# Double-buffering the T1 weight-sum quarter in the seven-product pair loop, with its loads, accumulating DMAs and landing semaphores rearranged

A Trainium2 kernel in raw Bass, reviewed for correctness before it was run.

## The reference

~~~python
import math
import jax
import jax.numpy as jnp
from jax import lax
import numpy as np
D_MODEL = 1024
BATCH = 1
SEQ = 128
DEPTH = 2
DEC_BATCH = 1
DEC_SEQ = 512
PAST_LEN = 128
GRID_W = 64
D_A = D_MODEL
FOURIER_GROUPS = 4
FOURIER_GROUP_DIM = D_A // FOURIER_GROUPS
D_B = D_MODEL
CONV_K = 3
FC_IN = 2 * D_A + 4 * D_B
SSD_EXPAND = 2
SSD_D_INNER = SSD_EXPAND * D_MODEL
SSD_HEAD_DIM = 64
SSD_HEADS = SSD_D_INNER // SSD_HEAD_DIM
SSD_GROUPS = 8
SSD_D_STATE = 128
SSD_CONV_DIM = SSD_D_INNER + 2 * SSD_GROUPS * SSD_D_STATE
SSD_IN = SSD_D_INNER + SSD_CONV_DIM + 2 * SSD_HEADS
CHUNK = 128
EPS = 1e-6
kernel_name = "hybrid_fourier_shortconv_ssd_diffusion_step"
def rmsnorm(x, g):
    xf = x.astype(jnp.float32)
    y = xf * lax.rsqrt(jnp.mean(xf * xf, axis=-1, keepdims=True) + EPS)
    return (y * g.astype(jnp.float32)).astype(x.dtype)
def dwconv3(u, w, rows, row_len):
    bsz, L, C = u.shape
    ug = u.reshape(bsz, rows, row_len, C)
    up = jnp.pad(ug, ((0, 0), (0, 0), (1, 1), (0, 0)))
    y = up[:, :, :-2] * w[0] + up[:, :, 1:-1] * w[1] + up[:, :, 2:] * w[2]
    return y.reshape(bsz, L, C)
def fc_mixer(h, w_in, conv_w, w_out, rows, row_len):
    bsz, L, _ = h.shape
    proj = h @ w_in
    u_a, z_a, b_b, c_b, v_b, z_b = jnp.split(proj, 6, axis=-1)
    ua = u_a.astype(jnp.float32).reshape(bsz, L, FOURIER_GROUPS, FOURIER_GROUP_DIM)
    y_a = jnp.fft.fftn(ua, axes=(1, 3), norm="ortho").real.reshape(bsz, L, D_A).astype(h.dtype)
    y_a = y_a * jax.nn.silu(z_a)
    y_b = b_b * dwconv3(c_b * v_b, conv_w, rows, row_len)
    y_b = y_b * jax.nn.silu(z_b)
    return jnp.concatenate([y_a, y_b], axis=-1) @ w_out
def ssd_scan(x, dt, a, b_in, c_in, h0):
    bsz, L, H, P = x.shape
    G, N = b_in.shape[2], b_in.shape[3]
    R = H // G
    nc = L // CHUNK
    xd = (x * dt[..., None]).reshape(bsz, nc, CHUNK, G, R, P)
    la_cum = jnp.cumsum((dt * a).reshape(bsz, nc, CHUNK, G, R), axis=2)
    bc = b_in.reshape(bsz, nc, CHUNK, G, N)
    cc = c_in.reshape(bsz, nc, CHUNK, G, N)
    causal = jnp.tril(jnp.ones((CHUNK, CHUNK), dtype=bool))[None, None, :, :, None, None]
    seg = la_cum[:, :, :, None] - la_cum[:, :, None, :]
    decay = jnp.exp(jnp.where(causal, seg, -jnp.inf))
    cb = jnp.einsum('bclgn,bcsgn->bclsg', cc, bc)
    y_diag = jnp.einsum('bclsgr,bcsgrp->bclgrp', decay * cb[..., None], xd)
    decay_to_end = jnp.exp(la_cum[:, :, -1:] - la_cum)
    st = jnp.einsum('bclgn,bclgr,bclgrp->bcgrpn', bc, decay_to_end, xd)
    chunk_decay = jnp.exp(la_cum[:, :, -1])
    def step(hc, inp):
        st_c, dec_c = inp
        return hc * dec_c[..., None, None] + st_c, hc
    h_final, h_in = lax.scan(step, h0.reshape(bsz, G, R, P, N),
                             (jnp.swapaxes(st, 0, 1), jnp.swapaxes(chunk_decay, 0, 1)))
    h_in = jnp.swapaxes(h_in, 0, 1)
    y_off = jnp.einsum('bclgn,bcgrpn,bclgr->bclgrp', cc, h_in, jnp.exp(la_cum))
    y = (y_diag + y_off).reshape(bsz, L, H, P)
    return y, h_final.reshape(bsz, H, P, N)
def ssd_mixer(h, w_in, conv_w, conv_b, dt_bias, a_log, d_skip, norm_g, w_out, h0_f, h0_b):
    bsz, L, _ = h.shape
    proj = h @ w_in
    z = proj[..., :SSD_D_INNER]
    xbc = proj[..., SSD_D_INNER:SSD_D_INNER + SSD_CONV_DIM]
    dt_raw = proj[..., SSD_D_INNER + SSD_CONV_DIM:]
    xbc = jax.nn.silu(dwconv3(xbc, conv_w, 1, L) + conv_b).astype(jnp.float32)
    xs = xbc[..., :SSD_D_INNER].reshape(bsz, L, SSD_HEADS, SSD_HEAD_DIM)
    bs = xbc[..., SSD_D_INNER:SSD_D_INNER + SSD_GROUPS * SSD_D_STATE].reshape(bsz, L, SSD_GROUPS, SSD_D_STATE)
    cs = xbc[..., SSD_D_INNER + SSD_GROUPS * SSD_D_STATE:].reshape(bsz, L, SSD_GROUPS, SSD_D_STATE)
    dt = jax.nn.softplus(dt_raw.astype(jnp.float32).reshape(bsz, L, 2, SSD_HEADS)
                         + dt_bias.astype(jnp.float32))
    a = -jnp.exp(a_log.astype(jnp.float32))
    y_f, hf = ssd_scan(xs, dt[:, :, 0], a[0], bs, cs, h0_f.astype(jnp.float32))
    flip = lambda t: jnp.flip(t, axis=1)
    y_b, hb = ssd_scan(flip(xs), flip(dt[:, :, 1]), a[1], flip(bs), flip(cs), h0_b.astype(jnp.float32))
    y = y_f + flip(y_b) + d_skip.astype(jnp.float32)[:, None] * xs
    y = y.reshape(bsz, L, SSD_D_INNER) * jax.nn.silu(z.astype(jnp.float32))
    yg = y.reshape(bsz, L, SSD_GROUPS, SSD_D_INNER // SSD_GROUPS)
    yg = yg * lax.rsqrt(jnp.mean(yg * yg, axis=-1, keepdims=True) + EPS)
    y = yg.reshape(bsz, L, SSD_D_INNER) * norm_g.astype(jnp.float32)
    return y.astype(h.dtype) @ w_out, hf.astype(h.dtype), hb.astype(h.dtype)
def trunk(x, cond, rows, row_len, h0, w_mod, b_mod, norm_g, fc_w_in, fc_conv_w, fc_w_out,
          ssd_w_in, ssd_conv_w, ssd_conv_b, ssd_dt_bias, ssd_a_log, ssd_d, ssd_norm_g,
          ssd_w_out, final_norm_g):
    cond_act = jax.nn.silu(cond)
    states = []
    for layer in range(DEPTH):
        shift, scale, gate = jnp.split(cond_act @ w_mod[layer] + b_mod[layer], 3, axis=-1)
        hm = rmsnorm(x, norm_g[layer]) * (1 + scale[:, None]) + shift[:, None]
        i = layer // 2
        if layer % 2 == 0:
            out = fc_mixer(hm, fc_w_in[i], fc_conv_w[i], fc_w_out[i], rows, row_len)
        else:
            out, hf, hb = ssd_mixer(hm, ssd_w_in[i], ssd_conv_w[i], ssd_conv_b[i], ssd_dt_bias[i],
                                    ssd_a_log[i], ssd_d[i], ssd_norm_g[i], ssd_w_out[i],
                                    h0[:, i, 0], h0[:, i, 1])
            states.append(jnp.stack([hf, hb], axis=1))
        x = x + gate[:, None] * out
    return rmsnorm(x, final_norm_g), jnp.stack(states, axis=1)
def setup_inputs(seed: int = 0) -> dict:
    key = jax.random.key(seed)
    ks = jax.random.split(key, 24)
    nrm = lambda k, shape, s: jax.random.normal(k, shape, jnp.float32) * s
    ne = (DEPTH + 1) // 2
    no = DEPTH // 2
    dt0 = jnp.exp(jax.random.uniform(ks[14], (no, 2, SSD_HEADS), jnp.float32,
                                     minval=math.log(1e-3), maxval=math.log(1e-1)))
    return {
        "x_prompt": nrm(ks[0], (BATCH, SEQ, D_MODEL), 1.0),
        "x_sample": nrm(ks[1], (DEC_BATCH, DEC_SEQ, D_MODEL), 1.0),
        "state_ssm": nrm(ks[2], (DEC_BATCH, no, 2, SSD_HEADS, SSD_HEAD_DIM, SSD_D_STATE), 0.3),
        "c": nrm(ks[3], (DEC_BATCH, D_MODEL), 1.0),
        "c_ctx": nrm(ks[4], (D_MODEL,), 1.0),
        "w_mod": nrm(ks[5], (DEPTH, D_MODEL, 3 * D_MODEL), D_MODEL ** -0.5),
        "b_mod": nrm(ks[6], (DEPTH, 3 * D_MODEL), 0.02),
        "norm_g": 1.0 + nrm(ks[7], (DEPTH, D_MODEL), 0.02),
        "fc_w_in": nrm(ks[8], (ne, D_MODEL, FC_IN), D_MODEL ** -0.5),
        "fc_conv_w": nrm(ks[9], (ne, CONV_K, D_B), CONV_K ** -0.5),
        "fc_w_out": nrm(ks[10], (ne, D_A + D_B, D_MODEL), (D_A + D_B) ** -0.5),
        "ssd_w_in": nrm(ks[11], (no, D_MODEL, SSD_IN), D_MODEL ** -0.5),
        "ssd_conv_w": nrm(ks[12], (no, CONV_K, SSD_CONV_DIM), CONV_K ** -0.5),
        "ssd_conv_b": nrm(ks[13], (no, SSD_CONV_DIM), 0.02),
        "ssd_dt_bias": dt0 + jnp.log(-jnp.expm1(-dt0)),
        "ssd_a_log": jnp.log(jax.random.uniform(ks[15], (no, 2, SSD_HEADS), jnp.float32, minval=1.0, maxval=16.0)),
        "ssd_d": 1.0 + nrm(ks[16], (no, SSD_HEADS), 0.1),
        "ssd_norm_g": 1.0 + nrm(ks[17], (no, SSD_D_INNER), 0.02),
        "ssd_w_out": nrm(ks[18], (no, SSD_D_INNER, D_MODEL), SSD_D_INNER ** -0.5),
        "final_norm_g": 1.0 + nrm(ks[19], (D_MODEL,), 0.02),
    }
def reference(x_prompt, x_sample, state_ssm, c, c_ctx, w_mod, b_mod, norm_g, fc_w_in, fc_conv_w,
              fc_w_out, ssd_w_in, ssd_conv_w, ssd_conv_b, ssd_dt_bias, ssd_a_log, ssd_d,
              ssd_norm_g, ssd_w_out, final_norm_g):
    params = (w_mod, b_mod, norm_g, fc_w_in, fc_conv_w, fc_w_out, ssd_w_in, ssd_conv_w,
              ssd_conv_b, ssd_dt_bias, ssd_a_log, ssd_d, ssd_norm_g, ssd_w_out, final_norm_g)
    h0_ctx = jnp.zeros((x_prompt.shape[0],) + state_ssm.shape[1:], x_prompt.dtype)
    y_prompt, new_state_ssm = trunk(x_prompt, c_ctx[None, :], 1, x_prompt.shape[1], h0_ctx, *params)
    rows = x_sample.shape[1] // GRID_W
    y_sample, _ = trunk(x_sample, c, rows, GRID_W, state_ssm, *params)
    return (y_prompt, y_sample, new_state_ssm)
_drawn_inputs = setup_inputs
def setup_inputs(seed=0):
    import zlib
    import numpy as np
    out = dict(_drawn_inputs(seed))
    spreads = {}
    factors = {'ssd_d': 4.353, 'ssd_norm_g': 6.856, 'final_norm_g': 2.801}
    for name, (base, spread) in spreads.items():
        noise = np.random.default_rng([zlib.crc32(name.encode()), seed]).standard_normal(out[name].shape)
        drawn = base * np.exp(spread * noise) if base else spread * noise
        out[name] = jnp.asarray(drawn.astype(out[name].dtype))
    for name, factor in factors.items():
        out[name] = (out[name] * factor).astype(out[name].dtype)
    return out
~~~

## The kernel before

This version passed the check below.

Parts that the change does not touch are left out, as marked.

~~~python
from contextlib import ExitStack
import concourse.bass as bass
from concourse import mybir
F32 = mybir.dt.float32
F32R = mybir.dt.float32r
ALU = mybir.AluOpType
ACT = mybir.ActivationFunctionType
P = 128
D = 1024
KT = D // P
LAT, CTX = 512, 128
TOK = LAT + CTX
NT = TOK // P
SEGS = ((0, LAT), (LAT, TOK))
HALF = TOK // 2
FC_IN = 6 * D
UNIT = 1024
RING = 4
EPS = 1e-6
N_PLAIN = 4
PAIRS = range(2, 24)
PARTS = 7
N_OUT = 16
OUT0 = 160
IN1 = OUT0 + N_OUT
G = 8
UPG = 6
OUT1 = IN1 + G * UPG
UNITS = OUT1 + N_OUT
SKIPPED = OUT0 // 4 - 1
HEADS = 32
DI = 2048
SSD_IN = 6208
# ... lines 34 to 41 left out
def build_step(nc, A, outs):
    y_prompt, y_sample, new_state = outs
    mod_scr = nc.dram_tensor("mod_scr", (4, 2, D), F32, kind="Internal").ap()
    x1_scr = nc.dram_tensor("x1_scr", (P, NT * D), F32, kind="Internal").ap()
    l_scr = nc.dram_tensor("l_scr", (64, TOK), F32, kind="Internal").ap()
    y_scr = nc.dram_tensor("y_scr", (P, 16, TOK), F32, kind="Internal").ap()
# ... lines 48 to 52 left out
    with ctx:
        def sb(name, shape, dt=F32):
            return ctx.enter_context(nc.sbuf_tensor(name, shape, dt))
        def sem(name):
            return ctx.enter_context(nc.semaphore(name))
        PS = ctx.enter_context(nc.psum_tensor("PS", [P, 8, 512], F32))
# ... lines 59 to 80 left out
        with nc.sbuf_tensor("under", [P, 20480], F32), nc.sbuf_tensor("s_ops", [P, 5120], F32R) as s_ops:
            pass
        NBIG = 26500
# ... lines 84 to 109 left out
        HG = 129
# ... lines 111 to 115 left out
        ab = carve(5120 + 8 * TOK + 2304, 5, 4, P)
        d02_sb = carve(0, 2 * HG)
        e01 = carve(512, 2, 256)
        cv_c = carve(0, 2, TOK)
        cv = carve(1280, 2, TOK)
        cc = carve(2560, 2, TOK)
        sz_b = carve(3840, 2, TOK)
        mod_row = carve(25600, 512)
        bias_rows = carve(19456, D)
        gate0 = carve(20480, 2, D)
        gtmp0 = carve(22528, 2, 512)
        xn1 = carve(5120, 2, D)
        xT1 = carve(5120 + 2048, KT, TOK)
        gtmp = carve(25100, 2, 512)
        fin_g = carve(17408, D)
        sq_junk = carve(15360, 2, D)
        dtw_raw = carve(24000, KT, 64)
        flat = lambda v: v.rearrange("p a b -> p (a b)")
        qhi = [flat(w_hi[:, :, :])[:, 512 * r:512 * r + 512] for r in range(PARTS)]
        qlo = [flat(w_lo[:, :, :])[:, 512 * r:512 * r + 512] for r in range(PARTS)]
        qraw = [flat(raw_w[:, :, :])[:, 512 * r:512 * r + 512] for r in range(PARTS)]
        b22_raw = (qraw[6], flat(raw_w[:, :, :])[:, 3584:4096])
        u2 = carve(26112, HALF)
        by_kt = lambda v: v.rearrange("p (k n) -> p k n", k=4)
        S1raw, S3raw, S2raw = carve(5120, 4, HALF), carve(6400, 4, HALF), carve(7680, 4, HALF)
        S1 = (by_kt(s_ops[:, 0:1280]), by_kt(s_ops[:, 1280:2560]))
        S3 = (by_kt(s_ops[:, 2560:3840]), by_kt(s_ops[:, 3840:5120]))
        S2 = (by_kt(flat(y_hi[:, :, :])), by_kt(flat(y_lo[:, :, :])))
        S4 = (h_hi[:, 0:4, HALF:TOK], h_lo[:, 0:4, HALF:TOK])
        S4raw = xT0[:, 0:4, HALF:TOK]
        at = [0]
        def take(*dims):
            n = 1
            for d in dims:
                n *= d
            v = carve(at[0], *dims)
            at[0] += n
            return v
        cvx = take(3, TOK)
        cvC = take(2, TOK)
        th = take(TOK)
        zth = take(2, 256)
        xb = take(NT, 384)
# ... lines 159 to 178 left out
        GTW = 206
        GT = take(G, GTW)
        CPG = take(G, 16)
# ... lines 182 to 208 left out
            sem("acc_step"), sem("red_ready"), sem("row_copied"), sem("row_stored"), sem("bias_landed"))
        x_back, gate_landed = sem("x_back"), sem("gate_landed")
        yh_done, yl_done, y_even_used = sem("yh_done"), sem("yl_done"), sem("y_even_used")
        out_ready, out_evac, x_updated = sem("out_ready"), sem("out_evac"), sem("x_updated")
        p3_landed, stored = sem("p3_landed"), sem("stored")
        dtm_done, w_full, cbj_done, cbd_done, dx_step, dx_done = (
            sem("dtm_done"), sem("w_full"), sem("cbj_done"), sem("cbd_done"), sem("dx_step"), sem("dx_done"))
        cpg_ready, cp0_ready, dt_rows = sem("cpg_ready"), sem("cp0_ready"), sem("dt_rows")
        (dtw_landed, tot_copied, bc_landed, dtw_hi, dtw_lo, dtp_ready, cum_ready, tab_dve, tab_act, tables_ready) = (sem(n) for n in (
            "dtw_landed", "tot_copied", "bc_landed", "dtw_hi", "dtw_lo", "dtp_ready", "cum_ready", "tab_dve", "tab_act", "tables_ready"))
        (proj_free, z_ready, zth_done, cen_done, tap_step, th_done, conv_done, grp_done) = (sem(n) for n in (
            "proj_free", "z_ready", "zth_done", "cen_done", "tap_step", "th_done", "conv_done", "grp_done"))
        (tr_ready, tok_done, h0_landed, h_T, hs0_done, cb_ready, cbc_done, xw_done, st_ready, st_done, hd_done) = (sem(n) for n in (
            "tr_ready", "tok_done", "h0_landed", "h_T", "hs0_done", "cb_ready", "cbc_done", "xw_done", "st_ready", "st_done", "hd_done"))
        (sc_ready, sc_done, small_stored, m_done, exp_done, g_done, y_ready, t_done, pool_step, u_done, a_step, gz_done) = (sem(n) for n in (
            "sc_ready", "sc_done", "small_stored", "m_done", "exp_done", "g_done", "y_ready", "t_done", "pool_step", "u_done", "a_step", "gz_done"))
        (sqy_done, msy_done, ry_done, yn_done, ytr_ready, yt_done, fg_landed, fin_done) = (sem(n) for n in (
            "sqy_done", "msy_done", "ry_done", "yn_done", "ytr_ready", "yt_done", "fg_landed", "fin_done"))
        y_stored = [sem(f"y_stored{i}") for i in range(2)]
        lfb_landed = [sem(f"lfb_landed{i}") for i in range(2)]
        half_landed = [sem(f"half_landed{k}") for k in range(2)]
        t1_summed, t3_summed, t_landed, v_sums = sem("t1_summed"), sem("t3_summed"), sem("t_landed"), sem("v_sums")
        s_done, s_hi = sem("s_done"), sem("s_hi")
        modw_landed = [sem(f"modw_landed{t}") for t in range(2)]
        p1_copied, combined, gates_done = sem("p1_copied"), sem("combined"), sem("gates_done")
        conv_mult, centered = sem("conv_mult"), sem("centered")
        block = ctx.enter_context(nc.Block())
        def pair_base(n):
            return N_PLAIN + PARTS * (n - 2)
        def split_hi(act, u, slot):
            act.wait_ge(landed[slot], 16 * (u // RING + 1 - (SKIPPED if u >= OUT0 else 0)) if isinstance(u, int) else u[1])
            un = u if isinstance(u, int) else u[0]
            if isinstance(u, int) and OUT0 <= u < OUT0 + RING:
                act.wait_ge(unit_used, pair_base(23) + min(2 * (u - OUT0) + 2, PARTS))
            elif not isinstance(u, int) or u >= RING:
                act.wait_ge(unit_used, un - (RING - 1))
            act.activation(w_hi[:, slot, :], raw_w[:, slot, :], ACT.Copy).then_inc(hi_ready, 1)
        def split_lo(dve, u, slot):
            un = u if isinstance(u, int) else u[0]
            dve.wait_ge(hi_ready, un + 1)
            dve.tensor_tensor(w_lo[:, slot, :], raw_w[:, slot, :], w_hi[:, slot, :].bitcast(F32),
                              ALU.subtract).then_inc(lo_ready, 1)
        def pair_view(pair):
            return PS[:, 2 * pair:2 * pair + 2, 0:HALF]
        def halves(v):
            return v.rearrange("p (s n) -> p s n", s=2)
        def h_wait(eng, layer, kt):
            eng.wait_ge(h_odd_ready if kt % 2 else h_ready, KT // 2 * layer + kt // 2 + 1)
        def channel_tile(pe, slot, pair):
            for kt in range(KT):
                ws = slice(kt * P, (kt + 1) * P)
# ... lines 260 to 264 left out
        def norm_act(act):
            junk = carve(20480, D)
            for t in range(NT + 2):
# ... lines 268 to 272 left out
                if t >= 2:
                    act.wait_ge(xt_ready, t - 1)
                    b = 2 * (t % 2)
                    act.activation(xT0[:, :, (t - 2) * P:(t - 1) * P],
                                   PS[:, b:b + 2, :].rearrange("p b (k n) -> p (b k) n", n=P),
                                   ACT.Copy).then_inc(xt_done, 1)
        def norm_pool(pool, layer):
            for t in range(NT):
# ... lines 281 to 310 left out
        def h_dve(dve, c):
# ... lines 312 to 314 left out
            for k in range(4 * c, 4 * c + 4):
# ... lines 316 to 318 left out
                if k % 2:
                    dve.wait_ge(hh_done, k)
                    dve.tensor_tensor(h_lo[:, k - 1, :], xT0[:, k - 1, :], h_hi[:, k - 1, :].bitcast(F32), ALU.subtract).then_inc(h_ready, 1)
        def h_pool(pool):
            for k in range(1, KT, 2):
                pool.wait_ge(hh_done, k + 1)
                pool.tensor_tensor(h_lo[:, k, :], xT0[:, k, :], h_hi[:, k, :].bitcast(F32), ALU.subtract).then_inc(h_odd_ready, 1)
        def h_act(act, k):
            act.wait_ge(v_done, 2 * (k + 1))
            act.activation(h_hi[:, k, :], xT0[:, k, :], ACT.Copy).then_inc(hh_done, 1)
        RING_STEPS = (list(range(8)) + list(range(16, 24)), list(range(8, 16)) + list(range(24, 32)))
        SPLITS = (list(range(24)), RING_STEPS[1])
        SPLIT_BASE = (0, len(SPLITS[0]))
        TAIL = (range(8, 16), range(0, 8))
# ... lines 333 to 349 left out
        def out_slot_wait(eng, layer, q):
# ... lines 351 to 354 left out
            if r < 2:
                if layer == 0:
                    eng.wait_ge(unit_used, pair_base(23) + 2)
                return
            last = RING_STEPS[layer][r - 2]
# ... lines 360 to 363 left out
        def y_split_act(act, layer, q):
# ... lines 365 to 368 left out
            out_slot_wait(act, layer, q)
            act.activation(out_split_dst(layer, q)[0], out_src(layer, q), ACT.Copy).then_inc(yh_done, 1)
        def y_split_dve(dve, layer, q):
            dve.wait_ge(yh_done, SPLIT_BASE[layer] + SPLITS[layer].index(q) + 1)
            hi, lo = out_split_dst(layer, q)
            dve.tensor_tensor(lo, out_src(layer, q), hi.bitcast(F32), ALU.subtract).then_inc(yl_done, 1)
        def out_next_unit(eng, split, u):
            if u + RING < UNITS:
# ... lines 377 to 403 left out
        OUT_TILES = {2: 22, 4: 23, 9: 24, 10: 25, 11: 26, 12: 27, 13: 28, 14: 29, 15: 30, 16: 31}
# ... lines 405 to 488 left out
        TPAIR = (2, 4, 2, 4, 6)
# ... lines 490 to 594 left out
        def early_sp(sp, j):
            if j == 4:
                for v in (6, 7):
                    sp.wait_ge(lo_ready, OUT1 + v - 3)
                    out_load(sp, 1, v)
                for r in range(2):
# ... lines 601 to 612 left out
        def early_act(act, k):
            act.wait_ge(y_back[k // 2], 16)
            act.activation(h_hi[:, k, :], h_lo[:, k, :].bitcast(F32), ACT.Copy).then_inc(eh_done, 1)
        def early_dve(dve, k):
            dve.wait_ge(eh_done, k + 1)
            dve.tensor_tensor(h_lo[:, k, :], h_lo[:, k, :].bitcast(F32), h_hi[:, k, :].bitcast(F32), ALU.subtract).then_inc(el_done, 1)
        def early_pe(pe, k):
            if k == 0:
                pe.wait_ge(proj_free, 9 * G)
            if k % 2 == 0:
                pe.wait_ge(lo_ready, OUT1 + k // 2 + 1)
            pe.wait_ge(el_done, k + 1)
            for t in range(4):
# ... lines 626 to 644 left out
        def mod_copy_act(act, c):
            act.wait_ge(wm_used, c + 1)
            act.activation(mod_sb, PS[:, 6:8, :], ACT.Copy).then_inc(mod_copied, 1)
        def unit_part_pe(pe, u, kts):
            if kts[0] == 0:
                pe.wait_ge(lo_ready, u + 1)
            for kt in kts:
                if u == 0:
# ... lines 653 to 688 left out
        PAIR_COLS = {n: pair_cols(n) for n in PAIRS}
        H0, H1 = slice(0, HALF), slice(HALF, TOK)
        B11, T2, B21, T3, T1, T4, B22 = range(PARTS)
        BANK = (0, 1, 2, 3, 0, 1, 2)
# ... lines 693 to 704 left out
        def part_pe(pe, n, r):
            pe.wait_ge(lo_ready, pair_base(n) + r + 1)
            for kt in range(4):
                ws = slice(kt * P, (kt + 1) * P)
                hh, hl = token_part(r, kt)
                for j, (w, h) in enumerate(((qhi[r], hh), (qhi[r], hl), (qlo[r], hh))):
                    mm = pe.matmul(PS[:, BANK[r], 0:HALF], w[:, ws], h, start=(kt == 0 and j == 0), stop=(kt == 3 and j == 2))
            mm.then_inc(unit_used, 3 if (n, r) == (23, B22) else 1)
        def pair_pe(pe, n):
            if n == 7:
# ... lines 715 to 735 left out
            pe.wait_ge(p1_copied, n - 1)
            part_pe(pe, n, T1)
            pe.wait_ge(combined, sums(n, U2))
            part_pe(pe, n, T4)
            pe.wait_ge(combined, sums(n, C11))
            if n == 2:
                pe.wait_ge(s_done, 8)
            part_pe(pe, n, B22)
        def quarter_wait(eng, n, q):
            eng.wait_ge(half_landed[q % 2], (16, 32)[q % 2] * (n - 1))
        def part_hi(act, n, r):
            if n == 2:
                act.wait_ge(unit_used, r // 2 + 1)
            else:
                act.wait_ge(unit_used, pair_base(n - 1) + r + 1)
            if r in (B11, B21, B22):
                quarter_wait(act, n, {B11: 0, B21: 1, B22: 3}[r])
            elif r in (T1, T3):
                act.wait_ge(t1_summed if r == T1 else t3_summed, 16 * (n - 1))
            else:
                act.wait_ge(v_sums, 2 * (n - 2) + {T2: 1, T4: 2}[r])
            act.activation(qhi[r], b22_raw[n % 2] if r == B22 else qraw[r], ACT.Copy).then_inc(hi_ready, 3 if (n, r) == (23, B22) else 1)
        def part_lo(dve, n, r):
            dve.wait_ge(hi_ready, pair_base(n) + r + 1)
            dve.tensor_tensor(qlo[r], b22_raw[n % 2] if r == B22 else qraw[r], qhi[r].bitcast(F32), ALU.subtract).then_inc(
                lo_ready, 3 if (n, r) == (23, B22) else 1)
        def weights_pool(pool, n):
            pool.wait_ge(t_landed, 32 * (n - 1))
            for slot, kt0, col, summed in ((T1, 0, PAIR_COLS[n][0], t1_summed), (T3, 4, PAIR_COLS[n][1], t3_summed)):
                pool.dma_start(qraw[slot].rearrange("p (k n) -> p k n", n=P), fc_src[:, kt0:kt0 + 4, col:col + P],
                               accum_op=ALU.add).then_inc(summed, 16)
        def weights_dve(dve, n):
            dve.wait_ge(t1_summed, 16 * (n - 1))
            quarter_wait(dve, n, 1)
            if n > 2:
                dve.wait_ge(lo_ready, pair_base(n - 1) + T4 + 1)
            dve.tensor_tensor(qraw[T2], b22_raw[n % 2], qraw[T1], ALU.add).then_inc(v_sums, 1)
            dve.wait_ge(v_sums, 2 * n - 3)
            dve.tensor_tensor(qraw[T4], qraw[T2], qraw[B21], ALU.add).then_inc(v_sums, 1)
        def pair_dst(n):
            return {"u": ut, "za": sz_a, "c": cv_c, "v": cv, "b": cv_c, "zb": sz_b}[kind(n)]
        def fourier_first_pe(pe):
            pe.wait_ge(lo_ready, 4)
            pe.wait_ge(act_freed, 2)
            channel_tile(pe, 3, 1)
            dft_pe(pe, 0)
        def dft_pe(pe, i):
            pe.wait_ge(ub_ready, 2 * i + 2)
            if i == 0:
                pe.wait_ge(act_freed, 3)
                pe.wait_ge(dft_landed, 32)
            else:
                pe.wait_ge(ya_done, 2 * i)
            if i == 3:
                pe.wait_ge(row_copied, 1)
            for b, src in enumerate((2, 3, 0, 1, None)):
                if b == 4:
                    pe.wait_ge(ab_act, 4 * i + 1)
# ... lines 794 to 807 left out
        def s_hi_act(act, k):
# ... lines 809 to 811 left out
            if k == 3:
                act.wait_ge(unit_used, 4)
            act.activation(hi, raw, ACT.Copy).then_inc(s_hi, 1)
        def s_lo_dve(dve, k):
            hi, lo = (S2, S3, S1, S4)[k]
            raw = (S2raw, S3raw, S1raw, S4raw)[k]
            dve.wait_ge(s_hi, k + 1)
            if k == 3:
                dve.wait_ge(unit_used, 4)
            dve.tensor_tensor(lo, raw, hi.bitcast(F32), ALU.subtract).then_inc(s_done, 1)
        def fourier_first_act(act):
            for k in range(4):
                act.wait_ge(unit_used, k + 1)
                src = pair_view(2 if k == 2 else k % 2)
                if k < 2:
                    act.activation(halves(ut[:, k, :]), src, ACT.Copy).then_inc(act_freed, 1)
                else:
                    act.activation(halves(sz_a[:, k - 2, :]), src, ACT.Silu).then_inc(act_freed, 1)
# ... lines 830 to 843 left out
        def dft_act(act, i):
            act.wait_ge(gd_ready, 5 * i + 1)
            if i:
                act.wait_ge(ab_dve, i)
            act.activation(d02_sb, PS[:, 4, 0:2 * HG], ACT.Copy).then_inc(ab_act, 1)
            if i:
                act.wait_ge(ld_ready, 2 * i)
            for b, r in ((2, 0), (3, 2), (4, 4)):
                act.wait_ge(gd_ready, 5 * i + b + 1)
                both = PS[:, 4 + b % 4, 0:2 * HG].rearrange("p (c m) -> p c m", c=2)
                act.activation(ab[:, r, 0:2, :], both[:, :, 0:P], ACT.Copy)
                act.activation(ab[:, r, 2:4, :], both[:, :, P:0:-1], ACT.Copy).then_inc(ab_act, 1)
        def pair_act(act, n):
            k = kind(n)
            dst = pair_dst(n)
            act.wait_ge(unit_used, pair_base(n) + B11 + 1)
            if n > 2:
                act.wait_ge(combined, sums(n - 1, C11))
            act.activation(s1, PS[:, BANK[B11], 0:HALF], ACT.Copy).then_inc(p1_copied, 1)
            if n < 23:
                part_hi(act, n + 1, B11)
# ... lines 865 to 931 left out
        def fourier_first_dve(dve):
            dve.wait_ge(v_done, 2 * KT)
            dve.tensor_tensor(S1raw, xT0[:, 0:4, H1], xT0[:, 4:8, H1], ALU.subtract).then_inc(s_done, 1)
            dve.wait_ge(act_freed, 1)
            fold_dve(dve, 0)
            dve.tensor_tensor(S3raw, xT0[:, 0:4, H0], xT0[:, 0:4, H1], ALU.subtract).then_inc(s_done, 1)
            dve.wait_ge(s_done, 2)
            dve.tensor_tensor(S2raw, S1raw, xT0[:, 0:4, H0], ALU.subtract).then_inc(s_done, 1)
            dve.wait_ge(act_freed, 2)
            fold_dve(dve, 1)
# ... lines 942 to 959 left out
        def tap_center(act, i, j):
            act.wait_ge(yb_done, 2 * i)
            act.wait_ge(conv_mult, 6 * i + 2 + j)
            act.activation(cc[:, j, :], cv[:, j, :], ACT.Copy, scale=par2[:, 24 + 2 * i + j:25 + 2 * i + j]).then_inc(centered, 1)
        def tap_left(dve, i, j):
            a, b = [v[:, j, :].rearrange("p (r n) -> p r n", n=64) for v in (cv, cc)]
# ... lines 966 to 982 left out
        MOD_TILE = {2: 0, 3: 2, 5: 5, 7: 8, 8: 11, 9: 12, 11: 13, 12: 14, 13: 15, 15: 16, 16: 17, 17: 18, 19: 19, 20: 20, 21: 21}
        def pair_dve(dve, n):
# ... lines 985 to 988 left out
            if n < 23:
                part_lo(dve, n + 1, B11)
            dve.wait_ge(unit_used, base + T2 + 1)
            dve.wait_ge(p1_copied, n - 1)
            if n > 2:
                dve.wait_ge(combined, sums(n - 1, C12))
            dve.tensor_tensor(u2, PS[:, BANK[T2], 0:HALF], s1, ALU.add).then_inc(combined, 1)
            if k == "b":
                tap_left(dve, i, 0)
# ... lines 998 to 1010 left out
            if n < 23:
                weights_dve(dve, n + 1)
            dve.wait_ge(unit_used, base + T3 + 1)
            dve.wait_ge(combined, sums(n, U2))
            dve.tensor_tensor(u3, u2, PS[:, BANK[T3], 0:HALF], ALU.add).then_inc(combined, 1)
            if n < 23:
                part_lo(dve, n + 1, T2)
            else:
                y_split_dve(dve, 0, 0)
            dve.wait_ge(unit_used, base + T1 + 1)
            dve.wait_ge(combined, sums(n, U3))
            dve.tensor_tensor(dst[:, 1, H1], PS[:, BANK[T1], 0:HALF], u3, ALU.subtract).then_inc(combined, 1)
            dve.tensor_tensor(u2, PS[:, BANK[T1], 0:HALF], u2, ALU.subtract).then_inc(combined, 1)
            if n < 23:
                part_lo(dve, n + 1, B21)
# ... lines 1026 to 1043 left out
            else:
                y_split_dve(dve, 0, 1)
                split_lo(dve, OUT0 + 1, 1)
            dve.wait_ge(unit_used, base + B22 + 1)
            dve.wait_ge(combined, sums(n, TS))
            dve.tensor_tensor(dst[:, 1, H0], PS[:, BANK[B22], 0:HALF], u2, ALU.add).then_inc(combined, 1)
            if k == "u":
                dve.wait_ge(combined, sums(n, C12))
# ... lines 1052 to 1096 left out
        def mod_row_act(act, c):
            act.wait_ge(red_ready, c + 1)
            if c:
                act.wait_ge(row_stored, 16 * c)
            act.activation(mod_row, PS[:, (4, 4, 5, 4)[c], :], ACT.Copy).then_inc(row_copied, 1)
        def bias_load(pool, c):
            if c:
                pool.wait_ge(acc_step, 16 * c - 14)
            b_flat = A["b_mod"].rearrange("a n -> (a n)").rearrange("(o n) -> o n", o=1)
            pool.dma_start(bias_rows[0:1, :], b_flat[:, 2048 + 1024 * c:3072 + 1024 * c]).then_inc(bias_landed, 16)
        def row_store(pool, c):
            pool.wait_ge(row_copied, c + 1)
            pool.dma_start(mod_scr[c].rearrange("c (b n) -> (c b) n", n=512), mod_row[0:P:32, :]).then_inc(row_stored, 16)
        def mod_load(pool, m):
            if m < 2:
                pool.wait_ge(s_done, 8)
            else:
                pool.wait_ge(acc_step, 2 * m - 2)
            c, k = m // 8, m % 8
            src = wm_src[0][:, k, 2048:3072] if c == 0 else wm_src[1][:, k, 1024 * (c - 1):1024 * c]
            pool.dma_start(mod_w[:, m % 2, :], src).then_inc(modw_landed[m % 2], 16)
        def yb_pool(pool, i):
            for j in range(2):
                pool.wait_ge(conv_mult, 6 * i + (4, 6)[j])
                pool.wait_ge(gates_done, 6 + 2 * i + j + 1)
                pool.tensor_tensor(yT[:, 8 + 2 * i + j, :], cc[:, j, :], sz_b[:, j, :], ALU.mult).then_inc(yb_done, 1)
        MOD_LOADS = {2: (2,), 3: (3, 4), 4: (5, 6), 5: (7,), 6: (8, 9), 7: (10,), 8: (11, 12), 9: (13,), 10: (14,), 12: (15,), 13: (16,),
                     14: (17,), 16: (18,), 17: (19,), 18: (20,), 20: (21,), 21: (22,), 22: (23,)}
        def pair_pool(pool):
            weights_pool(pool, 2)
            pool.wait_ge(s_done, 8)
            pool.memset(bias_rows, 0.0).then_inc(pool_set, 1)
            pool.wait_ge(pool_set, 4)
            bias_load(pool, 0)
            mod_load(pool, 0)
            mod_load(pool, 1)
            for n in PAIRS:
                if n < 23:
                    weights_pool(pool, n + 1)
                if n in (12, 16, 20):
                    yb_pool(pool, (n - 12) // 4)
                for m in MOD_LOADS.get(n, ()):
                    mod_load(pool, m)
                if n == 4:
                    bias_load(pool, 1)
                if n == 8:
                    row_store(pool, 0)
                if n == 9:
                    bias_load(pool, 2)
                if n == 16:
                    row_store(pool, 1)
                if n == 17:
                    bias_load(pool, 3)
            yb_pool(pool, 3)
            for m in range(24, 32):
                mod_load(pool, m)
                if m == 25:
                    row_store(pool, 2)
        def ssd_unit_src(g, k):
            if k < 4:
                col = (DI + 256 * g, DI + 256 * g + P, 2 * DI + P * g, 2 * DI + D + P * g)[k]
                return ssd_src[:, :, bass.ds(col, P)]
            return ssd_src[:, 4 * (k - 4):4 * (k - 4) + 4].rearrange("p k (g n) -> p k g n", n=64)[:, :, bass.ds(4 * g, 4)]
        def ssd_load(sp, g, k, slot):
            dst = raw_w[:, slot, :].rearrange("p (k n) -> p k n", n=P)
            if k >= 4:
                dst = raw_w[:, slot, :].rearrange("p (k g n) -> p k g n", k=4, n=64)
            sp.dma_start(dst, ssd_unit_src(g, k)).then_inc(landed[slot], 16)
        def state_view(t, d, g):
            return t[0, 0, d].rearrange("(g j q) p n -> (q p) g j n", j=2, q=2)[:, bass.ds(g, 1), :, :]
        def lfb_load(sp, g, c, slot):
            src = l_scr.rearrange("(g r) t -> g r t", r=8)[bass.ds(g, 1), :, c * P:(c + 1) * P]
            sp.dma_start(lfb[:, slot, :, :], src.partition_broadcast(P)).then_inc(lfb_landed[slot], 16)
        def table(tab, off, n):
            return tab[:, 0:200].rearrange("p (c k) -> p c k", c=NT)[:, :, off:off + n]
        def all_tables(off, n):
            return GT[:, :, 0:200].rearrange("p g (c k) -> p c g k", c=NT)[:, :, :, off:off + n]
        EL, DTO, WDT, DEC, DLT, NLB = 0, 8, 16, 24, 32, 36
# ... lines 1175 to 1186 left out
        def dt_weights_act(act):
# ... lines 1188 to 1190 left out
            for d in range(2):
                act.activation(wd[0][:, :, :, 4 * d:4 * d + 4], src[:, :, d], ACT.Copy).then_inc(dtw_hi, 1)
        def dt_weights_dve(dve):
            dve.wait_ge(unit_used, OUT0 + 12)
            for d in range(2):
                dve.wait_ge(dtw_hi, d + 1)
                dve.tensor_tensor(wd[1][:, :, :, 4 * d:4 * d + 4], dtw_raw.rearrange("p k (d g h) -> p k d g h", d=2, g=G)[:, :, d],
                                  wd[0][:, :, :, 4 * d:4 * d + 4].bitcast(F32), ALU.subtract).then_inc(dtw_lo, 1)
        def conv_params_dve(dve):
            dve.wait_ge(x_updated, 10)
# ... lines 1201 to 1237 left out
        def first_half_pe(pe, k, s):
            u = IN1 + k
            pair = k % 2
            if s == 0:
                pe.wait_ge(lo_ready, u + 1)
                pe.wait_ge(out_evac, 9)
                if k == 1:
# ... lines 1245 to 1266 left out
        def dt_act(act, stage_no):
            if stage_no == 0:
                act.wait_ge(dtp_ready, 1)
                act.activation(halves(lrow[0:64, :]), PS[0:64, 4:6, 0:HALF], ACT.Copy).then_inc(dt_rows, 1)
            elif stage_no == 1:
                act.wait_ge(bc_landed, 48)
# ... lines 1273 to 1278 left out
            elif stage_no == 2:
                act.wait_ge(cum_ready, 1)
                act.activation(tL, PS[:, 4, 0:320].rearrange("p (c r) -> p c r", c=NT), ACT.Copy).then_inc(tab_act, 1)
                act.wait_ge(tab_dve, 14)
                act.activation(tX, tT, ACT.Exp).then_inc(tab_act, 1)
            else:
                act.wait_ge(cum_ready, 2)
                act.activation(lrow[0:64, :], PSf[0:64, 3072:3072 + TOK], ACT.Copy).then_inc(yt_done, 1)
                act.activation(all_tables(EL, 8), by_group(tL), ACT.Exp)
                act.wait_ge(tot_copied, 1)
# ... lines 1289 to 1356 left out
        TAP_RANGES = {0: ((0, 0, HALF - 1), (0, HALF - 1, HALF), (1, HALF, LAT - 1), (1, LAT, TOK - 1)),
                      2: ((0, 1, HALF), (1, HALF, HALF + 1), (1, HALF + 1, LAT), (1, LAT + 1, TOK))}
        BODY = {
# ... lines 1360 to 1381 left out
        LAST = {
# ... lines 1383 to 1400 left out
        PROLOGUE = """
# ... lines 1402 to 1615 left out
        def ssd_dve(dve, B):
# ... lines 1617 to 1625 left out
            for ev, a in B.steps("DVE"):
# ... lines 1627 to 1661 left out
                elif ev == "M":
                    cnt, slot = B.count2(k)
                    dve.wait_ge(lfb_landed[slot], 16 * cnt + 16)
                    if k >= 2:
                        dve.wait_ge(g_done, b0 + k - 1)
# ... lines 1667 to 1706 left out
        def ssd_pool(pool, B):
# ... lines 1708 to 1711 left out
            def xh(c):
                return xb[:, c, 0:256].rearrange("p (h q) -> p h q", h=4)
            def heads(col):
                return col.unsqueeze(2).to_broadcast([P, 4, 64])
            def hv(v):
# ... lines 1717 to 1762 left out
        def ssd_sp(sp, B):
            g, n = B.g, B.n
            b0 = 5 * g
            for ev, a in B.steps("SP"):
# ... lines 1767 to 1773 left out
                if ev == "ld":
                    u, slot = B.unit(k)
                    sp.wait_ge(lo_ready, u + 3)
                    if B.static and n + 1 >= G:
                        out_load(sp, 1, k)
# ... lines 1779 to 1791 left out
                        sp.wait_ge(h_T, g + 1)
                        for d in range(2):
                            sp.dma_start(h0r[:, 2 * d:2 * d + 2, :], state_view(A["state_ssm"], d, g + 1)[:, 0]).then_inc(h0_landed, 16)
                elif ev == "yst":
                    _, r = B.count2(k)
                    sp.wait_ge(yt_done, b0 + k + 2)
                    sp.dma_start(y_scr[:, bass.ds(2 * g, 2), k * P:(k + 1) * P], ysb[:, r, :, :]).then_inc(y_stored[r], 16)
        def all_groups(eng, part):
            part(eng, Body(-1, 1, ssd=False))
            with eng.Fori(0, 3) as i:
                part(eng, Body(i, 0))
                part(eng, Body(i, 1))
            part(eng, Body(3, 0))
            part(eng, Body(3, 1, proj=False))
        PAR_DMAS = 6
        def quarter_load(sp, dst, kt0, col, landed_sem):
            sp.dma_start(dst.rearrange("p (k n) -> p k n", n=P), fc_src[:, kt0:kt0 + 4, col:col + P]).then_inc(landed_sem, 16)
        def slot_wait(sp, n, r):
            sp.wait_ge(lo_ready, pair_base(n - 1) + r + 1 if n > 2 else r // 2 + 1)
        def quarter_loads(sp, n):
            left, right = PAIR_COLS[n]
            slot_wait(sp, n, B11)
            quarter_load(sp, qraw[B11], 0, left, half_landed[0])
            slot_wait(sp, n, B21)
            if n > 2:
                sp.wait_ge(v_sums, 2 * (n - 2))
            quarter_load(sp, qraw[B21], 4, left, half_landed[1])
            sp.wait_ge(lo_ready, pair_base(n - 2) + B22 + 1 if n > 3 else 4)
            quarter_load(sp, b22_raw[n % 2], 4, right, half_landed[1])
            slot_wait(sp, n, T3)
            quarter_load(sp, qraw[T3], 0, right, t_landed)
            slot_wait(sp, n, T1)
            quarter_load(sp, qraw[T1], 0, right, t_landed)
        def out_load(sp, layer, v):
            u = (OUT0, OUT1)[layer] + v
            w = (v + (4 if layer and v >= 8 else 0)) % 8
            sp.dma_start(raw_w[:, u % 4, :].rearrange("p (k n) -> p k n", k=2),
                         wout_src[layer][:, 2 * w:2 * w + 2, 512 * (v // 8):512 * (v // 8) + 512]).then_inc(landed[u % 4], 16)
        @block.sync
        def _(sp):
            xs = A["x_sample"][0].rearrange("(t p) d -> p t d", p=P)
            for t in range(NT):
                sp.dma_start(x[:, t, :], xs[:, t, :] if t < 4 else A["x_prompt"][0]).then_inc(x_landed[t], 16)
            sp.dma_start(praw[0:96, 0, :], A["ssd_conv_w"].rearrange("a k (t n) -> (a k t) n", n=P)).then_inc(par_landed, 16)
            sp.dma_start(praw[96:128, 0, :], A["ssd_conv_b"].rearrange("a (t n) -> (a t) n", n=P)).then_inc(par_landed, 16)
            sp.dma_start(praw[0:16, 1, :], A["norm_g"].rearrange("a (t n) -> (a t) n", n=P)).then_inc(par_landed, 16)
            sp.dma_start(praw[16:40, 1, :], A["fc_conv_w"].rearrange("a k (t n) -> (a k t) n", n=P)).then_inc(par_landed, 16)
            sp.dma_start(praw[40:56, 1, :], A["ssd_norm_g"].rearrange("a (t n) -> (a t) n", n=P)).then_inc(par_landed, 16)
            sp.dma_start(praw[56:72, 1, :], A["b_mod"].rearrange("a (t n) -> (a t) n", n=P)[0:16, :]).then_inc(par_landed, 16)
            def chunk_load(c):
                for t in range(KT):
                    src = wm_src[0][:, t, 0:2 * D].rearrange("p (s n) -> p s n", s=2)[:, :, 512 * c:512 * c + 512]
                    sp.dma_start(wm[:, t], src).then_inc(wm_landed[2 * c + t // 4], 16)
            def first_load(u):
                col = (0, P, D, D + P)[u]
                sp.dma_start(raw_w[:, u, :], fc_src[:, :, col:col + P]).then_inc(landed[u], 16)
            chunk_load(0)
            first_load(0)
# ... lines 1850 to 1857 left out
            for n in PAIRS:
                quarter_loads(sp, n)
            sp.wait_ge(v_sums, 2 * len(PAIRS))
            for v in range(8):
                sp.wait_ge(lo_ready, pair_base(23) + 2 * v + 2 if v < 3 else OUT0 + v - 3)
                out_load(sp, 0, v)
            sp.wait_ge(unit_used, OUT0)
# ... lines 1865 to 1870 left out
            for v in range(8, N_OUT):
                sp.wait_ge(lo_ready, OUT0 + v - 3)
                out_load(sp, 0, v)
                if v == 11:
# ... lines 1875 to 1878 left out
            for k in range(4):
                sp.wait_ge(lo_ready, IN1 + k - 3)
                ssd_load(sp, 0, k, k)
            sp.wait_ge(x_updated, 10)
            sp.dma_start(x1_scr[:, 0:4 * D], x[:, 0:4, :].rearrange("p t d -> p (t d)")).then_inc(y_stored[0], 16)
            sp.dma_start(x1_scr[:, 4 * D:5 * D], x[:, 4, :]).then_inc(y_stored[1], 16)
            for k in range(4, 6):
                sp.wait_ge(lo_ready, IN1 + k - 3)
                ssd_load(sp, 0, k, k % RING)
            all_groups(sp, ssd_sp)
# ... lines 1889 to 1897 left out
            for v in range(8, N_OUT):
                sp.wait_ge(lo_ready, OUT1 + v - 3)
                out_load(sp, 1, v)
                if v == 9:
# ... lines 1902 to 2042 left out
_INS = ["x_prompt", "x_sample", "state_ssm", "c", "c_ctx", "w_mod", "b_mod", "norm_g", "fc_w_in", "fc_conv_w", "fc_w_out",
        "ssd_w_in", "ssd_conv_w", "ssd_conv_b", "ssd_dt_bias", "ssd_a_log", "ssd_d", "ssd_norm_g", "ssd_w_out", "final_norm_g"]
_OUTS = [(1, CTX, D), (1, LAT, D), (1, 1, 2, HEADS, 64, P)]
def kernel(**inputs):
# ... lines 2047 to 2053 left out
    for name, a in given.items():
        arrays[f"in_{name}_dram"] = a
        args[name] = nc.dram_tensor(f"in_{name}_dram", a.shape, mybir.dt.from_np(a.dtype), kind="ExternalInput").ap()
    outs = [nc.dram_tensor(f"out_{i}_dram", shape, F32, kind="ExternalOutput").ap() for i, shape in enumerate(_OUTS)]
# ... lines 2058 to 2061 left out
~~~

## The change

The pair loop forms weight sums for a seven-product block scheme; T1 is built by a plain load followed by an accumulating DMA, and `weights_dve` needs it early in each pair. The change gives the spare eighth quarter of `raw_w` to T1 instead of B22, so T1 alternates between `qraw[4]` and columns 3584:4096. Its load and its accumulate can then run one pair further ahead. `weights_pool` is split into `t1_pool` and `t3_pool`, `t_landed` into `t1_landed` and `t3_landed`, and B22 returns to a single slot loaded last.

~~~diff
--- before.py
+++ after.py
@@ -133,9 +133,9 @@
         flat = lambda v: v.rearrange("p a b -> p (a b)")
         qhi = [flat(w_hi[:, :, :])[:, 512 * r:512 * r + 512] for r in range(PARTS)]
         qlo = [flat(w_lo[:, :, :])[:, 512 * r:512 * r + 512] for r in range(PARTS)]
         qraw = [flat(raw_w[:, :, :])[:, 512 * r:512 * r + 512] for r in range(PARTS)]
-        b22_raw = (qraw[6], flat(raw_w[:, :, :])[:, 3584:4096])
+        t1_raw = (qraw[4], flat(raw_w[:, :, :])[:, 3584:4096])
         u2 = carve(26112, HALF)
         by_kt = lambda v: v.rearrange("p (k n) -> p k n", k=4)
         S1raw, S3raw, S2raw = carve(5120, 4, HALF), carve(6400, 4, HALF), carve(7680, 4, HALF)
         S1 = (by_kt(s_ops[:, 0:1280]), by_kt(s_ops[:, 1280:2560]))
@@ -226,9 +226,10 @@
             "sqy_done", "msy_done", "ry_done", "yn_done", "ytr_ready", "yt_done", "fg_landed", "fin_done"))
         y_stored = [sem(f"y_stored{i}") for i in range(2)]
         lfb_landed = [sem(f"lfb_landed{i}") for i in range(2)]
         half_landed = [sem(f"half_landed{k}") for k in range(2)]
-        t1_summed, t3_summed, t_landed, v_sums = sem("t1_summed"), sem("t3_summed"), sem("t_landed"), sem("v_sums")
+        t1_summed, t3_summed, t1_landed, t3_landed, v_sums = (
+            sem("t1_summed"), sem("t3_summed"), sem("t1_landed"), sem("t3_landed"), sem("v_sums"))
         s_done, s_hi = sem("s_done"), sem("s_hi")
         modw_landed = [sem(f"modw_landed{t}") for t in range(2)]
         p1_copied, combined, gates_done = sem("p1_copied"), sem("combined"), sem("gates_done")
         conv_mult, centered = sem("conv_mult"), sem("centered")
@@ -753,24 +754,29 @@
             elif r in (T1, T3):
                 act.wait_ge(t1_summed if r == T1 else t3_summed, 16 * (n - 1))
             else:
                 act.wait_ge(v_sums, 2 * (n - 2) + {T2: 1, T4: 2}[r])
-            act.activation(qhi[r], b22_raw[n % 2] if r == B22 else qraw[r], ACT.Copy).then_inc(hi_ready, 3 if (n, r) == (23, B22) else 1)
+            act.activation(qhi[r], t1_raw[n % 2] if r == T1 else qraw[r], ACT.Copy).then_inc(hi_ready, 3 if (n, r) == (23, B22) else 1)
         def part_lo(dve, n, r):
             dve.wait_ge(hi_ready, pair_base(n) + r + 1)
-            dve.tensor_tensor(qlo[r], b22_raw[n % 2] if r == B22 else qraw[r], qhi[r].bitcast(F32), ALU.subtract).then_inc(
+            dve.tensor_tensor(qlo[r], t1_raw[n % 2] if r == T1 else qraw[r], qhi[r].bitcast(F32), ALU.subtract).then_inc(
                 lo_ready, 3 if (n, r) == (23, B22) else 1)
-        def weights_pool(pool, n):
-            pool.wait_ge(t_landed, 32 * (n - 1))
-            for slot, kt0, col, summed in ((T1, 0, PAIR_COLS[n][0], t1_summed), (T3, 4, PAIR_COLS[n][1], t3_summed)):
-                pool.dma_start(qraw[slot].rearrange("p (k n) -> p k n", n=P), fc_src[:, kt0:kt0 + 4, col:col + P],
-                               accum_op=ALU.add).then_inc(summed, 16)
+        def t1_pool(pool, n):
+            pool.wait_ge(t1_landed, 16 * (n - 1))
+            col = PAIR_COLS[n][0]
+            pool.dma_start(t1_raw[n % 2].rearrange("p (k n) -> p k n", n=P), fc_src[:, 0:4, col:col + P],
+                           accum_op=ALU.add).then_inc(t1_summed, 16)
+        def t3_pool(pool, n):
+            pool.wait_ge(t3_landed, 16 * (n - 1))
+            col = PAIR_COLS[n][1]
+            pool.dma_start(qraw[T3].rearrange("p (k n) -> p k n", n=P), fc_src[:, 4:8, col:col + P],
+                           accum_op=ALU.add).then_inc(t3_summed, 16)
         def weights_dve(dve, n):
             dve.wait_ge(t1_summed, 16 * (n - 1))
             quarter_wait(dve, n, 1)
             if n > 2:
                 dve.wait_ge(lo_ready, pair_base(n - 1) + T4 + 1)
-            dve.tensor_tensor(qraw[T2], b22_raw[n % 2], qraw[T1], ALU.add).then_inc(v_sums, 1)
+            dve.tensor_tensor(qraw[T2], qraw[B22], t1_raw[n % 2], ALU.add).then_inc(v_sums, 1)
             dve.wait_ge(v_sums, 2 * n - 3)
             dve.tensor_tensor(qraw[T4], qraw[T2], qraw[B21], ALU.add).then_inc(v_sums, 1)
         def pair_dst(n):
             return {"u": ut, "za": sz_a, "c": cv_c, "v": cv, "b": cv_c, "zb": sz_b}[kind(n)]
@@ -1122,18 +1128,22 @@
                 pool.tensor_tensor(yT[:, 8 + 2 * i + j, :], cc[:, j, :], sz_b[:, j, :], ALU.mult).then_inc(yb_done, 1)
         MOD_LOADS = {2: (2,), 3: (3, 4), 4: (5, 6), 5: (7,), 6: (8, 9), 7: (10,), 8: (11, 12), 9: (13,), 10: (14,), 12: (15,), 13: (16,),
                      14: (17,), 16: (18,), 17: (19,), 18: (20,), 20: (21,), 21: (22,), 22: (23,)}
         def pair_pool(pool):
-            weights_pool(pool, 2)
+            t1_pool(pool, 2)
+            t3_pool(pool, 2)
+            t1_pool(pool, 3)
             pool.wait_ge(s_done, 8)
             pool.memset(bias_rows, 0.0).then_inc(pool_set, 1)
             pool.wait_ge(pool_set, 4)
             bias_load(pool, 0)
             mod_load(pool, 0)
             mod_load(pool, 1)
             for n in PAIRS:
                 if n < 23:
-                    weights_pool(pool, n + 1)
+                    t3_pool(pool, n + 1)
+                if n < 22:
+                    t1_pool(pool, n + 2)
                 if n in (12, 16, 20):
                     yb_pool(pool, (n - 12) // 4)
                 for m in MOD_LOADS.get(n, ()):
                     mod_load(pool, m)
@@ -1809,20 +1819,24 @@
         def slot_wait(sp, n, r):
             sp.wait_ge(lo_ready, pair_base(n - 1) + r + 1 if n > 2 else r // 2 + 1)
         def quarter_loads(sp, n):
             left, right = PAIR_COLS[n]
+            if n > 3:
+                sp.wait_ge(lo_ready, pair_base(n - 2) + T1 + 1)
+                sp.wait_ge(v_sums, 2 * (n - 4) + 1)
+            else:
+                sp.wait_ge(lo_ready, n + 1)
+            quarter_load(sp, t1_raw[n % 2], 0, right, t1_landed)
             slot_wait(sp, n, B11)
             quarter_load(sp, qraw[B11], 0, left, half_landed[0])
             slot_wait(sp, n, B21)
             if n > 2:
                 sp.wait_ge(v_sums, 2 * (n - 2))
             quarter_load(sp, qraw[B21], 4, left, half_landed[1])
-            sp.wait_ge(lo_ready, pair_base(n - 2) + B22 + 1 if n > 3 else 4)
-            quarter_load(sp, b22_raw[n % 2], 4, right, half_landed[1])
             slot_wait(sp, n, T3)
-            quarter_load(sp, qraw[T3], 0, right, t_landed)
-            slot_wait(sp, n, T1)
-            quarter_load(sp, qraw[T1], 0, right, t_landed)
+            quarter_load(sp, qraw[T3], 0, right, t3_landed)
+            slot_wait(sp, n, B22)
+            quarter_load(sp, qraw[B22], 4, right, half_landed[1])
         def out_load(sp, layer, v):
             u = (OUT0, OUT1)[layer] + v
             w = (v + (4 if layer and v >= 8 else 0)) % 8
             sp.dma_start(raw_w[:, u % 4, :].rearrange("p (k n) -> p k n", k=2),
~~~

## The check

The check is the build for the chip, then a run in the instruction-level simulator with its race detector on. The run must end, and the outputs must be finite and agree with the reference within bounds. The ways it can end:

A. it passes
B. a data race: two accesses to the same memory (SBUF, PSUM or DRAM) that nothing orders, a PSUM bank conflict among them
C. a semaphore race: a wait that different increments can meet, or an increment or clear that is not ordered with a wait and can change what the wait sees
D. deadlock or hang: instructions wait on each other for ever, whether the build finds the cycle, the simulator stops, or the run times out
E. NaN or inf turns up in an output or on the way
F. wrong values: finite, but they differ from the reference by more than the check allows
G. a read of memory that was never written or still holds another tile's data, or an access out of bounds
H. the build refuses the kernel: no space, an operand or instruction that the hardware rules do not allow, or a check of the builder such as low-precision accumulation
I. the chip stops the program with an error

## The review, before the run

**T1 buffer reuse.** `t1_raw[n % 2]` was last used by pair n-2. Its readers were `part_hi`/`part_lo` of T1 and the first add of `weights_dve(n-2)`. SP waits for `lo_ready` at `pair_base(n - 2) + T1 + 1` and for `v_sums` at `2 * (n - 4) + 1`, which is exactly that add. For n=2 and n=3, `n + 1` gives 3 and 4, the splits of plain units 2 and 3, which own quarters 4 and 7. Safe.

**B22 buffer, now single.** `slot_wait(sp, n, B22)` covers `part_lo(n-1, B22)`. The `v_sums` wait before the B21 load covers the T2 add of pair n-1. For n=2 the wait is 4, the split of unit 3. Safe.

**B11, B21 and T3.** The B11, B21 and T3 slot waits are unchanged. `half_landed[1]` still receives 32 per pair, and B21(n+1) cannot be issued until pair n's 32 has been met. T3(n+1) waits for `part_lo(n, T3)`, which implies `t3_summed` and so `t3_landed`. Safe.

**Hand-over to the output units.** v=2 takes quarters 4 and 5 after `pair_base(23) + 6`. v=3 takes quarter 6 and the spare after `lo_ready` 160 (151 + 6 + 3). T1(23) sits in the spare and is done at +5. Safe.

**Deadlock.** In iteration n, Pool now waits for T1(n+2). SP issues that load after `part_lo(n, B22)`, which appears to fall at the end of pair n-1, though that line is not shown. That is only a little later than the old wait. Mod loads for pair n are issued in iterations up to n, so none sits behind work that needs it. `t1_pool(3)` before the loop needs only `lo_ready` 4. No cycle found.

**`t1_landed`: the doubtful place.** Both buffers share this semaphore, and `t1_pool(n)` waits for `16 * (n - 1)`. That wait identifies T1(n) only if T1(n+1) cannot be issued before T1(n) has landed or Pool has passed its wait. The first trips give:

- T1(2) is issued at `lo_ready` 3.
- B11, B21, T3 and B22 of pair 2 need at most `lo_ready` 4.
- T1(3) is issued at `lo_ready` 4, the split of plain unit 3.

Nothing between them waits for T1(2) to land or for Pool to pass its wait. Two loads of 16 increments each can be outstanding while Pool waits for 16. Ten increments from T1(2) and six from T1(3) satisfy it.

Sharing the SP queue does not help. The Trainium skill's DMA page says completion is not FIFO per issuing engine, and that two in-flight DMAs need separate semaphores.

Later trips are no better. T1(n+1) follows `lo_ready >= pair_base(n-1) + 7`, which speaks of pair n-1's splits and not of T1(n).

**`t1_summed`: the same shape.** `t1_pool(pool, 2)`, `t3_pool(pool, 2)` and `t1_pool(pool, 3)` run with no wait for the first accumulate to complete. `weights_dve(2)` waits for `t1_summed` 16, and increments from the accumulate of pair 3 can contribute. In the loop, `t1_pool(n + 2)` is likewise not ordered after the consumers of `t1_summed` for n+1.

**What the old code did.** T3 and T1 of one pair shared `t_landed`, but the wait took the whole 32, and the next pair's loads followed consumption of the previous sums. In several other places, overlapping loads have one semaphore per slot: `landed[slot]`, `modw_landed[m % 2]`, `lfb_landed[slot]`; the stores have `y_stored[r]`. Even B21 waits for the joint 32 with B22. The changed T1 path departs from that rule; it needs `t1_landed[n % 2]` and `t1_summed[n % 2]` with per-slot counts.

**Numerics and shapes.** The same quarters and columns are added: left 0:4 onto T1, right 4:8 onto T3, then T2 = B22 + T1. Slices are 512 wide in all cases. No change in values if the ordering holds.

Least trust: the shared `t1_landed` and `t1_summed` under two generations in flight. A pass would require the detector to treat DMAs on one queue as completing in order.

A 14%, B 6%, C 74%, D 3%, E 0.5%, F 1%, G 0.5%, H 0.5%, I 0.5%.

Forecast: C.

## The result

The version failed with a semaphore race.

~~~text
SemaphoreRace: SP (I-98) increments semaphore 234:t1_landed from 16 to 32 and is not ordered after Pool (I-12607)'s wait for it >= 16, which can be met by SP (I-88) (incremented it to 16) and also by this update: on hardware the wait may pass after either.
~~~

## The repair

A later version passed the same check. Against the failing version:

~~~diff
--- before.py
+++ after.py
@@ -745,29 +745,31 @@
         def quarter_wait(eng, n, q):
             eng.wait_ge(half_landed[q % 2], (16, 32)[q % 2] * (n - 1))
         def part_hi(act, n, r):
             if n == 2:
                 act.wait_ge(unit_used, r // 2 + 1)
             else:
                 act.wait_ge(unit_used, pair_base(n - 1) + r + 1)
             if r in (B11, B21, B22):
                 quarter_wait(act, n, {B11: 0, B21: 1, B22: 3}[r])
-            elif r in (T1, T3):
-                act.wait_ge(t1_summed if r == T1 else t3_summed, 16 * (n - 1))
+            elif r == T3:
+                act.wait_ge(t3_summed, 16 * (n - 1))
             else:
-                act.wait_ge(v_sums, 2 * (n - 2) + {T2: 1, T4: 2}[r])
+                act.wait_ge(v_sums, 2 * (n - 2) + {T1: 1, T2: 1, T4: 2}[r])
             act.activation(qhi[r], t1_raw[n % 2] if r == T1 else qraw[r], ACT.Copy).then_inc(hi_ready, 3 if (n, r) == (23, B22) else 1)
         def part_lo(dve, n, r):
             dve.wait_ge(hi_ready, pair_base(n) + r + 1)
             dve.tensor_tensor(qlo[r], t1_raw[n % 2] if r == T1 else qraw[r], qhi[r].bitcast(F32), ALU.subtract).then_inc(
                 lo_ready, 3 if (n, r) == (23, B22) else 1)
         def t1_pool(pool, n):
             pool.wait_ge(t1_landed, 16 * (n - 1))
+            if n > 2:
+                pool.wait_ge(v_sums, 2 * n - 5)
             col = PAIR_COLS[n][0]
             pool.dma_start(t1_raw[n % 2].rearrange("p (k n) -> p k n", n=P), fc_src[:, 0:4, col:col + P],
                            accum_op=ALU.add).then_inc(t1_summed, 16)
         def t3_pool(pool, n):
             pool.wait_ge(t3_landed, 16 * (n - 1))
             col = PAIR_COLS[n][1]
             pool.dma_start(qraw[T3].rearrange("p (k n) -> p k n", n=P), fc_src[:, 4:8, col:col + P],
                            accum_op=ALU.add).then_inc(t3_summed, 16)
         def weights_dve(dve, n):
@@ -1819,18 +1821,20 @@
         def slot_wait(sp, n, r):
             sp.wait_ge(lo_ready, pair_base(n - 1) + r + 1 if n > 2 else r // 2 + 1)
         def quarter_loads(sp, n):
             left, right = PAIR_COLS[n]
             if n > 3:
                 sp.wait_ge(lo_ready, pair_base(n - 2) + T1 + 1)
                 sp.wait_ge(v_sums, 2 * (n - 4) + 1)
             else:
                 sp.wait_ge(lo_ready, n + 1)
+            if n > 2:
+                sp.wait_ge(t1_summed, 16 * (n - 2))
             quarter_load(sp, t1_raw[n % 2], 0, right, t1_landed)
             slot_wait(sp, n, B11)
             quarter_load(sp, qraw[B11], 0, left, half_landed[0])
             slot_wait(sp, n, B21)
             if n > 2:
                 sp.wait_ge(v_sums, 2 * (n - 2))
             quarter_load(sp, qraw[B21], 4, left, half_landed[1])
             slot_wait(sp, n, T3)
             quarter_load(sp, qraw[T3], 0, right, t3_landed)
~~~

## Which parts matter

Each of these was run through the same check:

- only the part of the repair at lines 754 to 757 (from `elif r in (T1, T3):`) of the failing version: failed with a semaphore race, as before
- only the part of the repair at lines 765 to 765 (from `col = PAIR_COLS[n][0]`) of the failing version: failed with a semaphore race, as before
- only the part of the repair at lines 1828 to 1828 (from `quarter_load(sp, t1_raw[n % 2], 0, right, t1_landed)`) of the failing version: passed the check

## Why

**The fault.** `quarter_load(sp, t1_raw[n % 2], 0, right, t1_landed)` adds 16 to one semaphore for every pair. `t1_pool` reads that semaphore with `pool.wait_ge(t1_landed, 16 * (n - 1))`. The change moved the T1 load to the head of `quarter_loads` and gave it two buffers. Nothing then made the load for one pair wait until Pool had consumed the load before it.

**The first trips on SP.** Pair 2 waits for `lo_ready` 3 (`n + 1`) and loads T1. B11, B21, T3 and B22 then wait for `lo_ready` 1, 2, 2 and 4. Pair 3 waits for `lo_ready` 4 and loads its T1.

From the first T1 load to the second that makes four wait-and-load couples, one more wait, and the load: ten instructions on. This agrees with I-88 and I-98 in the message if each wait and each load is one instruction.

All those `lo_ready` values come from splits of the plain units, so none says that T1 of pair 2 has landed. Pool's `t1_pool(pool, 2)` waits for 16. The load of pair 2 takes `t1_landed` to 16 and the load of pair 3 takes it to 32. With both in flight, increments from either can meet the wait, which is what the tool reports.

Later pairs repeat the shape. Before T1(n+1), SP waits for splits up to `pair_base(n-1) + 7` and for `v_sums` of pair n-1, never for T1(n).

**What cures it.** The decisive lines are these:

`if n > 2:`
`    sp.wait_ge(t1_summed, 16 * (n - 2))`

Alone, they passed. Before T1(n) is loaded, the accumulates of pairs 2 to n-1 must be complete: n-2 of them, 16 each. The accumulate of pair n-1 is issued only after Pool's wait on `t1_landed` for that pair. The next increment of `t1_landed` is therefore ordered after that wait.

This is a real ordering, not a silenced report. At most one T1 load awaits the end of its accumulate at a time.

The same lines close the matching hole on `t1_summed`. In the failing version Pool could issue the accumulate of pair 3 while that of pair 2 was in flight. Now the load of pair 3 needs `t1_summed` 16, and the accumulate of pair 3 needs that load. The semaphore therefore stands at the earlier value before the later accumulate can add to it.

**What is not needed for the check.** Two parts failed when applied alone, and the check passes without them:

- `pool.wait_ge(v_sums, 2 * n - 5)` holds the accumulate of pair n until the T2 add of pair n-1. It delays Pool, but SP's early T1 load stays free.
- The `part_hi` change makes ACT wait for `v_sums` `2 * (n - 2) + 1` in place of `t1_summed` for T1. That add already follows `weights_dve`'s wait on `t1_summed`. It does not touch `t1_landed`.

Together they would put the accumulate of pair n behind the consumers of the previous `t1_summed` value. With the SP wait present, the check does not need that.

**Not settled.** Only the `t1_landed` race was printed. That `t1_summed` has the same hole in the failing version follows from the code; whether the tool would have reported it next was not run. One semaphore per buffer parity was not run either.

## On a chip

It could do harm: the Trainium skill's page "DMA: Bandwidth & Descriptors" says that two DMAs in flight on one semaphore can let a wait pass before the first has fully landed, as seen on trn2. The accumulate could then meet bytes of `t1_raw[0]` still being loaded, and that page says a write that lands between an accumulate's read and its write is lost, so T1 and the sums built on it could be wrong. Four other loads stand between the two T1 loads on SP, so some SDMA engines would have to run well ahead of others; how often that happens is not shown.

## The review in hindsight

The review forecast C and named the cause the tool printed. The deciding step was listing the waits between the loads of T1(2) and T1(3) with values 3, at most 4, and 4, then noting that "Nothing between them waits for T1(2) to land or for Pool to pass its wait." It also refused to take the shared SP queue as an order.

One real flaw is the remedy. "it needs `t1_landed[n % 2]` and `t1_summed[n % 2]` with per-slot counts" is too strong. Both semaphores stayed single, and one SP wait on `t1_summed` passed.

The remark that `t1_pool(n + 2)` is "not ordered after the consumers of `t1_summed` for n+1" is true of the failing version. The run with the SP wait alone shows that the check asked for less: there the earlier accumulate's increments are complete before the later accumulate can start.

## What to carry to other kernels

When a change lets a load run one generation further ahead, recheck the semaphore it increments as well as the buffer it fills: a second buffer does not separate two loads that count on one semaphore. For each wait on a running count of DMAs, find the line that keeps the next increment from starting before that wait is met or the counted increments are complete, and test it on the first trips, where the reuse waits often take another form, as well as on the later ones. Issue order on one DMA queue is not that line. In this kernel the line that let the check pass made the next load wait for the completion of the previous load's accumulate; the reuse waits of the buffer stayed as well.
